# A change to a kernel

A Trainium2 kernel in raw Bass. Each change is traced through the code before it is run; then its result is given, and at the end why.

## The inputs

From the reference program:

~~~python
D_MODEL = 1024
BATCH = 1
SEQ = 256
DEPTH = 2
HEAD_DIM = 64
ROPE_THETA = 500000.0
ROT_DIM = HEAD_DIM // 4
GRID_W = 64
EPS = 1e-6
NEG_INF = -1e30
QBLK = 128
A_HEADS = 3 * D_MODEL // (4 * HEAD_DIM)
A_WIDTH = A_HEADS * HEAD_DIM
A_PATTERNS = ((128, 1), (512, 4), (2048, 16))
B_GROUP_DIM = 64
B_GROUPS = D_MODEL // (4 * B_GROUP_DIM)
B_WIDTH = B_GROUPS * B_GROUP_DIM
B_CHUNK = 128
EVEN_IN = 3 * A_WIDTH + 2 * B_WIDTH
C_HEADS = D_MODEL // (2 * HEAD_DIM)
C_Q_RANK = D_MODEL // 4
C_KV_RANK = D_MODEL // 8
C_NOPE = HEAD_DIM
C_ROPE = HEAD_DIM // 2
C_V = HEAD_DIM
D_HEADS = D_MODEL // (2 * HEAD_DIM)
D_KV_HEADS = 2
D_GROUP = D_HEADS // D_KV_HEADS
D_THETA = 10000.0
ODD_IN = C_Q_RANK + C_KV_RANK + C_ROPE + (D_HEADS + 2 * D_KV_HEADS) * HEAD_DIM
N_EXPERTS = 16
EC_FACTOR = 2
EXPERT_FF = 512
N_Q_HEADS = 8
N_KV_HEADS = 2
GROUP = N_Q_HEADS // N_KV_HEADS
WINDOW = 128
ATTN_BLOCK = WINDOW
Q_WIDTH = N_Q_HEADS * HEAD_DIM
KV_WIDTH = N_KV_HEADS * HEAD_DIM
def setup_inputs(seed=0):
    out = dict(first_inputs(seed))
    for name, value in second_inputs(seed + 1).items():
        if name != "x":
            out[name + "_2"] = value
    return out
def setup_inputs(seed=0):
    import zlib
    import numpy as np
    out = dict(_drawn_inputs(seed))
    spreads = {}
    factors = {'even_gmlp_norm': 2.966,
     'even_b_spatial': 2.881,
     'odd_cq_norm': 8.0,
     'odd_ckv_norm': 8.0,
     'odd_dq_norm': 8.0,
     'odd_dk_norm': 8.0,
     'norm_ffn1_2': 4.677,
     'norm_mix_2': 3.495,
     'norm_ffn2_2': 5.541,
     'attn_sinks_2': 18.126,
     'conv_ln_g_2': 22.343,
     'conv_ln_b_2': 23.126,
     'gate_a_b_2': 51.319,
     'gate_x_b_2': 33.801,
     'norm_final_2': 22.141,
     'conv_b_b_2': 8.0,
     'lru_conv_b_2': 4.944,
     'rel_bias_2': 3.226}
    for name, (base, spread) in spreads.items():
        noise = np.random.default_rng([zlib.crc32(name.encode()), seed]).standard_normal(out[name].shape)
        drawn = base * np.exp(spread * noise) if base else spread * noise
        out[name] = jnp.asarray(drawn.astype(out[name].dtype))
    for name, factor in factors.items():
        out[name] = (out[name] * factor).astype(out[name].dtype)
    return out
~~~

## The kernel

This version passes the check below. Parts that the changes do not touch are left out, as marked.

~~~python
from contextlib import ExitStack
import concourse.bass as bass
import numpy as np
from concourse import mybir
F32 = mybir.dt.float32
F32R = mybir.dt.float32r
BF16 = mybir.dt.bfloat16
ACT = mybir.ActivationFunctionType
ALU = mybir.AluOpType
AX = mybir.AxisListType
P = 128
T = 256
NT = T // P
D = 1024
KD = D // P
SLOT = 4096
RING = 6
EPS, LN_EPS = 1e-6, 1e-5
OFF = -1e30
E, CAP = 16, 32
GRP = P // CAP
FF = 2816
FT = FF // P
UNITS = 3 * FT
UNIT = SLOT // 4
SPLIT = 4
HD = 64
A_HEADS, C_HEADS, G_HEADS, S_HEADS = 12, 8, 8, 8
C_DIM = 96
KW = 31
LW = 4
STAGES = [("a_in", 6), ("a_out", 2), ("moe0", 3 * E), ("c_in", 3), ("c_up", 1), ("c_out", 2), ("moe1", 3 * E),
          ("ffn0", 17), ("s_in", 4), ("s_out", 2), ("ffn1", 17), ("ffn2", 17), ("r_in", 4), ("r_gate", 1),
          ("r_out", 2), ("ffn3", 17)]
START, N_SLOTS = {}, 0
# ... lines 36 to 38 left out
PARAMS = [("gains", 10 * KD), ("router", 2 * KD * E), ("gmlp", 256), ("wsT", 4 * P), ("bs", 4), ("cgain", 3),
          ("dgain", 640), ("sinks", 8), ("relb", 8), ("convw", 4 * KW), ("convb", 4), ("lng", 512), ("lnb", 512),
          ("rconvw", KD * LW), ("rconvb", KD), ("gab", KD), ("gxb", KD), ("lam", KD)]
CONSTS = [("ident", P), ("flip", P), ("band", 2 * T), ("ropeA", 4 * 16), ("ropeC", 4 * 32), ("ropeD", 4 * 64),
          ("iota", CAP), ("half", 32)]
def columns(parts):
    at, out = 0, {}
    for name, n in parts:
        out[name] = (at, at + n)
        at += n
    return out, at
PCOL, NPARAM = columns(PARAMS)
CCOL, NCONST = columns(CONSTS)
SPAN = 512
def build(nc, stream, params, consts, buckets, final_rows, x_in, out, debug):
    ctx = ExitStack()
    with ctx:
        def sb(name, shape, dt=F32):
            return ctx.enter_context(nc.sbuf_tensor(name, shape, dt))
        def sem(name):
            return ctx.enter_context(nc.semaphore(name))
# ... lines 60 to 62 left out
        xn = sb("xn", [P, NT, D])
# ... lines 64 to 71 left out
        stat = sb("stat", [P, 256])
        ones = sb("ones", [E, T])
        bank = [ctx.enter_context(nc.psum_tensor(f"bank{i}", [P, 512], F32)) for i in range(8)]
        spread = nc.dram_tensor("spread", [8, SPAN], F32)
        def pc(name):
            return par[:, PCOL[name][0]:PCOL[name][1]]
        def cc(name):
            return con[:, CCOL[name][0]:CCOL[name][1]]
        ident, flip = cc("ident"), cc("flip")
        gains = pc("gains").rearrange("p (n k) -> p n k", k=KD)
        W = work
        def region(at, shape):
            n = int(np.prod(shape))
            ap = W[:, at:at + n]
            if len(shape) == 2:
                return ap.rearrange("p (a b) -> p a b", a=shape[0])
            if len(shape) == 3:
                return ap.rearrange("p (a b c) -> p a b c", a=shape[0], b=shape[1])
            return ap
        def part(name, base, at, shape):
            return nc.alloc_sbuf_tensor_at(name, [P] + shape, F32R, offset=base + 4 * at)
        hT_hi = part("hT_hi", hT_base, 0, [KD, T])
        norm_lo, cat_lo = part("norm_lo", cat_base, 0, [KD, T]), part("cat_lo", xn_base, 0, [KD, T])
        act_hi, act_lo = part("act_hi", work_base, 3072, [2, T]), part("act_lo", work_base, 3584, [2, T])
        unit_hi, unit_lo = part("unit_hi", work_base, 5632, [SPLIT, UNIT]), part("unit_lo", work_base, 9728, [SPLIT, UNIT])
        TMP = 14848 - 3072
        probs = region(TMP, (3, NT * T))
        probsT = region(TMP + 2048, (2, 512))
        const_in = sem("const_in")
        params_in = sem("params_in")
        x_loaded = sem("x_loaded")
        slot_in = [sem(f"slot_in{i}") for i in range(RING)]
        slot_used = [sem(f"slot_used{i}") for i in range(RING)]
        x_ready = sem("x_ready")
        pow_ready = sem("pow_ready")
        sq_done = sem("sq_done")
        power_in = sem("power_in")
        power_out = sem("power_out")
        xn_done = sem("xn_done")
        turned = sem("turned")
        turn_out = [sem("turn_out_act"), sem("turn_out_dve")]
        turn_src = sem("turn_src")
        proj_done = [sem("proj0_done"), sem("proj1_done")]
        proj_free = [sem("proj0_free"), sem("proj1_free")]
        dve_step = sem("dve_step")
        gelu_done = sem("gelu_done")
        gating_in = sem("gating_in")
        gating_done = sem("gating_done")
# ... lines 120 to 140 left out
        unit_used = sem("unit_used")
# ... lines 142 to 165 left out
        def ge(eng, s, v):
            if v > 0:
                eng.wait_ge(s, v)
        def slot(n):
            return ring[:, n % RING, :]
        def loaded(eng, n):
            eng.wait_ge(slot_in[n % RING], 16 * (n // RING + 1))
        def used(eng, n):
            eng.wait_ge(slot_used[n % RING], n // RING + 1)
        def release(ins, n):
            ins.then_inc(slot_used[n % RING], 1)
        dve_steps = [0]
        def step(eng, ins):
            ins.then_inc(dve_step, 1)
            dve_steps[0] += 1
            eng.wait_ge(dve_step, dve_steps[0])
        NORMS = [0, 1, 2, 3, 5, 6, 7, 8, 9, 10]
        FINALS = [4, 11]
        def norm_groups(q):
            groups = []
            for b in range(4):
                pieces = [(xn[:, t, (2 * b + kk) * P:(2 * b + kk + 1) * P], kk * T + t * P, P, P)
                          for kk in range(2) for t in range(NT)]
                outs = [(hT[:, 2 * b + kk, :], (P, kk * T, T), gains[:, q, 2 * b + kk:2 * b + kk + 1])
                        for kk in range(2)]
                groups.append((pieces, outs))
            return groups
        def cat_groups():
            groups = []
            for b in range(4):
                pieces = [(cat[:, t, (2 * b + kk) * P:(2 * b + kk + 1) * P], kk * T + t * P, P, P)
                          for kk in range(2) for t in range(NT)]
                groups.append((pieces, [(hT[:, 2 * b:2 * b + 2, :].rearrange("p a b -> p (a b)"), (P, 0, 512), None)]))
            return groups
        def pair_groups(blocks):
            groups = []
            for i in range(0, len(blocks), 2):
                pieces, outs = [], []
                for kk, (src, rows, dst) in enumerate(blocks[i:i + 2]):
                    pieces += [(src(t), kk * T + t * P, rows, P) for t in range(NT)]
                    outs.append((dst, (rows, kk * T, T), None))
                groups.append((pieces, outs))
            return groups
        uA = region(0, (NT, FF))
        qkA = region(5632, (12, T))
        A_GROUPS = pair_groups([(lambda t, b=b: uA[:, t, b * P:(b + 1) * P], P, qkA[:, b, :]) for b in range(12)])
# ... lines 212 to 274 left out
        TURNS, TURN_AT = [], {}
# ... lines 276 to 282 left out
        SPLIT_TURNS = ("n0", "cat_a", "n2", "cat_c", "n4", "cat_s", "n6", "n7", "n9")
        TURN_DONE, totals = [], {}
        for name, (first, end) in TURN_AT.items():
            for g in range(first, end):
                signal = turn_lo if name in SPLIT_TURNS else turn_out[g % 2]
                totals[signal.name] = totals.get(signal.name, 0) + 1
                TURN_DONE.append((signal, totals[signal.name]))
        def turn_pe(pe, name, lo=0, hi=None):
            first, end = TURN_AT[name]
            for g in range(first + lo, end if hi is None else first + hi):
                if g >= 4:
                    pe.wait_ge(*TURN_DONE[g - 4])
                for src, at, rows, cols in TURNS[g][0]:
                    last = nc.tensor.transpose(bank[g % 4][0:rows, at:at + cols], src, ident)
                last.then_inc(turned, 1)
        def turn_evac(eng, which, name):
            for g in range(*TURN_AT[name]):
                if g % 2 != which:
                    continue
                eng.wait_ge(turned, g + 1)
                for dst, (rows, at, n), gain in TURNS[g][1]:
                    src = bank[g % 4][0:rows, at:at + n]
                    if which == 0:
                        last = nc.scalar.activation(dst, src, ACT.Copy, scale=1.0 if gain is None else gain)
                    elif gain is None:
                        last = nc.vector.tensor_copy(dst, src)
                    else:
                        last = nc.vector.tensor_scalar(dst, src, gain, None, ALU.mult)
                last.then_inc(turn_out[which], 1)
        def split_evac(eng, which, name, j):
            g = TURN_AT[name][0] + j
            if which == 0:
                eng.wait_ge(turned, g + 1)
            else:
                eng.wait_ge(turn_hi, TURN_DONE[g][1])
            low = cat_lo if name.startswith("cat") else norm_lo
            for kk in range(2):
# ... lines 320 to 330 left out
        def turns_out(eng, name):
            first, end = TURN_AT[name]
            for g in range(max(first, end - 2), end):
                eng.wait_ge(*TURN_DONE[g])
        def gate_unit(f):
            return max(3 * f - 1, 0)
        def up_unit(f):
            return max(3 * f, 1)
        def down_unit(f):
            return min(3 * f + 4, UNITS - 1)
        PASS = 8
        PASS_UNITS = 3 * PASS
        STAGE_UNITS = {"a_in": 24, "a_out": 8, "c_in": 12, "c_out": 8, "ffn0": UNITS, "s_out": 8, "ffn1": UNITS,
                       "ffn2": UNITS, "ffn3": UNITS}
        def slot_end(name, u):
            return u % 4 == 3 or u == STAGE_UNITS[name] - 1
        def low_count(name, u):
            return sum(1 for i in range(u + 1) if not slot_end(name, i))
        UNIT_BASE, LOW_BASE = {}, {}
# ... lines 350 to 352 left out
        def raw_unit(name, u):
            return slot(START[name] + u // 4)[:, (u % 4) * UNIT:(u % 4 + 1) * UNIT]
        def split_high(act, name, u, it=0):
            n = START[name] + u // 4
            if u % 4 == 0:
                act.wait_ge(slot_in[n % RING], 16 * (n // RING + 1) + 16 * it)
            if u >= SPLIT:
                act.wait_ge(unit_used, UNIT_BASE[name] + u - SPLIT + 1 + PASS_UNITS * it)
            nc.scalar.activation(unit_hi[:, u % SPLIT, :], raw_unit(name, u), ACT.Copy).then_inc(hi_done, 1)
        def split_low(v, name, u, it=0):
            n = START[name] + u // 4
            v.wait_ge(hi_done, UNIT_BASE[name] + u + 1 + PASS_UNITS * it)
            low = nc.vector.tensor_tensor(unit_lo[:, u % SPLIT, :], raw_unit(name, u),
                                          unit_hi[:, u % SPLIT, :].bitcast(F32), ALU.subtract)
            low.then_inc(slot_used[n % RING] if slot_end(name, u) else lo_done, 1)
        def high_ready(pe, name, u, it=0):
            pe.wait_ge(hi_done, UNIT_BASE[name] + u + 1 + PASS_UNITS * it)
        def low_ready(pe, name, u, it=0):
            n = START[name] + u // 4
            if slot_end(name, u):
                pe.wait_ge(slot_used[n % RING], n // RING + 1 + it)
            else:
                pe.wait_ge(lo_done, LOW_BASE[name] + low_count(name, u) + (PASS_UNITS - RING) * it)
        PROJ, PROJ_AT = [], {}
        SPLIT_PROJ = {"a_in": "n0", "a_out": "cat_a", "c_in": "n2", "c_out": "cat_c", "s_out": "cat_s"}
        def plain(n, width, last=True):
            w = slot(n).rearrange("p (k n) -> p k n", k=KD)
            return (n, KD, lambda k: w[:, k, 0:width], lambda k, t: hT[:, k, t * P:(t + 1) * P], width, last)
        def up(n, tiles, first, base, stride, width, last):
            return (n, tiles, lambda k: slot(n)[:, base + k * stride:base + k * stride + width],
                    lambda k, t: cT[:, first + k, t * P:(t + 1) * P], width, last)
        def stage(name, items):
            PROJ_AT[name] = (len(PROJ), len(PROJ) + len(items))
            PROJ.extend(items)
# ... lines 387 to 399 left out
        LAST_ADDS = {PROJ_AT[s][1] - 1 for s in ("a_out", "c_out", "s_out", "r_out")}
        def split_stage(m):
            for name in SPLIT_PROJ:
                first, end = PROJ_AT[name]
                if first <= m < end:
                    return name, m - first
            return None
        def late_up(m):
            return PROJ_AT["c_up"][0] + 2 <= m < PROJ_AT["c_up"][1]
        def proj_bank(m, t):
            return bank[(4 if split_stage(m) or late_up(m) else 0) + 2 * t + m % 2]
        def freed(m, t):
            return sum(1 for i in range(m + 1) if not (t == 1 and i in LAST_ADDS))
        def proj_pe(pe, name):
            for m in range(*PROJ_AT[name]):
                n, tiles, rhs, lhs, width, last_use = PROJ[m]
                loaded(pe, n)
                for t in range(NT):
                    if m >= 2 and not late_up(m):
                        ge(pe, proj_free[t], freed(m - 2, t))
                    for k in range(tiles):
                        mm = nc.tensor.matmul(proj_bank(m, t)[:, 0:width], lhs(k, t), rhs(k),
                                              start=(k == 0), stop=(k == tiles - 1))
                    if t == 1 and last_use:
                        release(mm, n)
                    else:
                        mm.then_inc(proj_done[t], 1)
        def split_proj_pe(pe, name):
            first, end = PROJ_AT[name]
            turns = TURN_AT[SPLIT_PROJ[name]][0]
            left_lo = cat_lo if SPLIT_PROJ[name].startswith("cat") else norm_lo
            for m in range(first, end):
                width = PROJ[m][4]
                for t in range(NT):
                    if m >= 2:
                        ge(pe, proj_free[t], freed(m - 2, t))
                for j in range(4):
                    u = 4 * (m - first) + j
                    high = unit_hi[:, u % SPLIT, :].rearrange("p (k c) -> p k c", k=2)
                    low = unit_lo[:, u % SPLIT, :].rearrange("p (k c) -> p k c", k=2)
                    if m == first:
                        pe.wait_ge(*TURN_DONE[turns + j])
                    high_ready(pe, name, u)
                    for kk in range(2):
                        for t in range(NT):
                            for left in (hT_hi, left_lo):
# ... lines 446 to 449 left out
                    for kk in range(2):
                        for t in range(NT):
                            mm = nc.tensor.matmul(proj_bank(m, t)[:, 0:width], hT_hi[:, 2 * j + kk, t * P:(t + 1) * P],
                                                  low[:, kk, 0:width], start=False, stop=(j == 3 and kk == 1),
                                                  skip_group_check=True)
                    mm.then_inc(unit_used, 1)
        def split_proj(eng, which, name, dst=None, midway=None):
            first, end = PROJ_AT[name]
# ... lines 458 to 463 left out
            for m in range(first, end):
# ... lines 465 to 467 left out
                if dst is not None:
                    proj_copy_one(eng, m, which, dst(m - first))
        def proj_out(eng, m, t):
            if split_stage(m):
                name, c = split_stage(m)
                eng.wait_ge(unit_used, UNIT_BASE[name] + 4 * c + 4)
            elif t == 1 and PROJ[m][5]:
                used(eng, PROJ[m][0])
            else:
                eng.wait_ge(proj_done[t], sum(1 for i in range(m + 1)
                                              if not (t == 1 and PROJ[i][5]) and split_stage(i) is None))
        def proj_copy_one(eng, m, t, dst):
            proj_out(eng, m, t)
            src = proj_bank(m, t)[:, 0:PROJ[m][4]]
            if t == 0:
                nc.scalar.activation(dst, src, ACT.Copy).then_inc(proj_free[t], 1)
            else:
                nc.vector.tensor_copy(dst, src).then_inc(proj_free[t], 1)
        def proj_copy(eng, name, t, dst):
            first, end = PROJ_AT[name]
            for m in range(first, end):
                proj_copy_one(eng, m, t, dst(m - first))
        def projected(eng, name):
            m = PROJ_AT[name][1] - 1
            eng.wait_ge(proj_free[0], freed(m, 0))
            eng.wait_ge(proj_free[1], freed(m, 1))
        def residual_add(v, name):
            first, end = PROJ_AT[name]
            for m in range(first, end):
                for t in range(NT):
                    proj_out(v, m, t)
                    xs = x[:, t, (m - first) * 512:(m - first + 1) * 512]
                    add = nc.vector.tensor_tensor(xs, proj_bank(m, t)[:, :], xs, ALU.add)
                    add.then_inc(x_ready if m == end - 1 and t == 1 else proj_free[t], 1)
        X_SOURCE = [(x_loaded, 16), (x_ready, 1), (scatter_added, 4), (x_ready, 2), (scatter_added, 8), (x_ready, 3),
                    (x_ready, 4), (x_ready, 5), (x_ready, 6), (x_ready, 7), (x_ready, 8), (x_ready, 9)]
        POWERS = {name: i for i, name in enumerate(
            ["n0", "gmlp", "n1", "n2", "heads", "n3", "f0", "n4", "n5", "ln", "n6", "n7", "n8", "n9", "f1"])}
        SS, MS, RS = 64, 66, 68
        def norm_act(act, p):
            act.wait_ge(*X_SOURCE[p])
            nc.scalar.activation(xn[:, 0, :], x[:, 0, :], ACT.Square, accum_out=stat[:, SS:SS + 1]).then_inc(sq_done, 1)
        def power_pool(pool, name, src, dst, w):
            pool.wait_ge(power_in, POWERS[name] + 1)
            nc.gpsimd.tensor_tensor(stat[:, dst:dst + w], stat[:, src:src + w], cc("half")[:, 0:w],
                                    ALU.pow).then_inc(power_out, 1)
        def norm_root(v, p, name):
            v.wait_ge(*X_SOURCE[p])
            nc.vector.tensor_tensor_reduce(xn[:, 1, :], x[:, 1, :], x[:, 1, :], 1.0, 0.0, ALU.mult, ALU.add,
                                           stat[:, SS + 1:SS + 2]).then_inc(sq_done, 1)
            v.wait_ge(sq_done, 2 * (p + 1))
            nc.vector.tensor_scalar(stat[:, MS:MS + 2], stat[:, SS:SS + 2], 1.0 / D, EPS, ALU.mult,
                                    ALU.add).then_inc(power_in, 1)
            v.wait_ge(power_out, POWERS[name] + 1)
        def norm_dve(v, p, q):
            norm_root(v, p, f"n{q}")
            for t in range(NT):
                nc.vector.tensor_scalar(xn[:, t, :], x[:, t, :], stat[:, RS + t:RS + t + 1], None,
                                        ALU.mult).then_inc(xn_done, 1)
            if f"n{q}" not in SPLIT_TURNS:
                turn_evac(v, 1, f"n{q}")
        def norm_pe(pe, q):
            pe.wait_ge(xn_done, 2 * (q + 1))
            turn_pe(pe, f"n{q}")
            if f"n{q}" not in SPLIT_TURNS:
                turns_out(pe, f"n{q}")
        def final_norm(v, p, i):
            norm_root(v, p, f"f{i}")
            v.wait_ge(final_in, 16 * (i + 1))
            for t in range(NT):
                last = nc.vector.scalar_tensor_tensor(x[:, t, :], x[:, t, :], stat[:, RS + t:RS + t + 1],
                                                      W[:, 0:D] if i else cat[:, 0, :], ALU.mult, ALU.mult)
            last.then_inc(x_ready, 1)
        def half_rows(h):
            return slice(64 * (h % 2), 64 * (h % 2) + 64)
        band = cc("band")
        HEADS = {
# ... lines 545 to 556 left out
        HEAD_AT = {"a": 0, "c": A_HEADS, "s": A_HEADS + C_HEADS + G_HEADS}
        SINK_NEG = 128
# ... lines 559 to 588 left out
        def attend_act(act, name):
            g0, heads = HEAD_AT[name], HEADS[name]
            for i in range(len(heads) + 2):
# ... lines 592 to 601 left out
                if i >= 2:
                    g = g0 + i - 2
                    act.wait_ge(probs_turned, g + 1)
                    ge(act, heads_done, g - 1)
                    nc.scalar.activation(probsT[:, g % 2, :], bank[6 + g % 2][:, :], ACT.Copy).then_inc(probsT_done, 1)
        def attend_dve(v, name, between=None):
            g0, heads = HEAD_AT[name], HEADS[name]
            for i in range(len(heads) + 3):
# ... lines 610 to 643 left out
                if between is not None:
                    between(i)
        def rope(v, items, half, signal=None, at=TMP):
            temps = []
            for view, cos, sin in items:
# ... lines 649 to 703 left out
        def a_mix_act(act):
            split_proj(act, 0, "a_in", lambda c: uA[:, 0, c * 512:c * 512 + PROJ[PROJ_AT["a_in"][0] + c][4]])
            projected(act, "a_in")
            act.wait_ge(params_in, 16)
            nc.scalar.activation(uA[:, :, 2304:2816], uA[:, :, 2304:2816], ACT.Gelu_apprx_tanh).then_inc(gelu_done, 1)
            turn_evac(act, 0, "a")
            attend_act(act, "a")
            split_proj(act, 0, "a_out")
# ... lines 712 to 784 left out
        def c_mix_act(act):
            split_proj(act, 0, "c_in", lambda c: uC[:, 0, c * 512:c * 512 + PROJ[PROJ_AT["c_in"][0] + c][4]])
            turn_evac(act, 0, "c1")
            proj_copy(act, "c_up", 0, lambda c: (upq[:, 0, 0:512], upq[:, 0, 512:768], upkv[:, 0, 0:512],
                                                 upkv[:, 0, 512:1024])[c])
            turn_evac(act, 0, "c2")
            attend_act(act, "c")
            split_proj(act, 0, "c_out")
# ... lines 793 to 913 left out
            def others():
                for k in range(0, KD, 2):
                    act.wait_ge(route_pe, s + 6 + k)
                    nc.scalar.activation(hsel[:, 1:GRP, k, :], bank[k % 4][:, P:].rearrange("p (g c) -> p g c", g=GRP - 1),
                                         ACT.Copy, scale=gains[:, q, k:k + 1]).then_inc(route_act, 1)
                act.wait_ge(route_pe, s + 14)
                nc.scalar.activation(pcur, bank[0][:, 0:T], ACT.Copy)
                nc.scalar.activation(putT[:, 1, :], bank[0][:, T:2 * T], ACT.Copy).then_inc(route_act, 1)
# ... lines 922 to 939 left out
        def moe_dve(v, l, n0):
# ... lines 941 to 943 left out
            nc.vector.tensor_reduce(stat[:, 72:74], bank[4][:, 0:NT * E].rearrange("p (t e) -> p t e", t=NT), AX.X,
                                    ALU.max, negate=True).then_inc(route_dve, 1)
            v.wait_ge(route_act, a + 1)
            step(v, nc.vector.reciprocal(stat[:, 76:78], stat[:, 74:76]))
# ... lines 948 to 978 left out
            def others():
                for k in range(1, KD, 2):
                    v.wait_ge(route_pe, s + 6 + k)
                    nc.vector.tensor_scalar(hsel[:, 1:GRP, k, :],
                                            bank[k % 4][:, P:].rearrange("p (g c) -> p g c", g=GRP - 1),
                                            gains[:, q, k:k + 1], None, ALU.mult).then_inc(route_dve, 1)
                v.wait_ge(route_pe, s + 15)
                nc.vector.tensor_copy(putT[:, 2:4, :].rearrange("p a b -> p (a b)"),
                                      bank[1][:, :]).then_inc(route_dve, 1)
# ... lines 988 to 1014 left out
        def moe_pool(pool, l):
            pool.wait_ge(route_act, 7 * l + 7)
            pool.wait_ge(route_dve, 11 * l + 11)
            with pool.Fori(1, E // GRP) as g:
                pool.wait_ge(scattered, 4 * l + g + 1)
                nc.gpsimd.tensor_copy(hcur.rearrange("p k c -> p (k c)"), W[:, bass.ds(g * (KD * P), KD * P)])
                nc.gpsimd.tensor_copy(pcur, W[:, bass.ds(g * T + 6144, T)]).then_inc(staged, 1)
        FFN_TURNS = {"ffn0": "n4", "ffn1": "n6", "ffn2": "n7", "ffn3": "n9"}
        def ffn_pe(pe, i):
            base, name = FT * i, f"ffn{i}"
            turns = TURN_AT[FFN_TURNS[name]][0]
            def hidden(f, u, at, it):
# ... lines 1027 to 1030 left out
                for k in range(KD):
                    if u == 0 and k % 2 == 0:
                        pe.wait_ge(*TURN_DONE[turns + k // 2])
                    nc.tensor.matmul(out, high[:, k, :], hT_hi[:, k, :], start=(k == 0), stop=False)
                    nc.tensor.matmul(out, high[:, k, :], norm_lo[:, k, :], start=False, stop=False)
                low_ready(pe, name, u, it)
                for k in range(KD):
                    mm = nc.tensor.matmul(out, low[:, k, :], hT_hi[:, k, :], start=False, stop=(k == KD - 1))
                mm.then_inc(unit_used, 1)
            def gate_up(f, it=0):
                if f >= 4:
                    pe.wait_ge(ffn_act, base + f - 3 + PASS * it)
                hidden(f, gate_unit(f), 0, it)
                hidden(f, up_unit(f), T, it)
            def down(f, it=0):
                u = down_unit(f)
                high_ready(pe, name, u, it)
                pe.wait_ge(ffn_act, base + f + 1 + PASS * it)
                for j in range(4):
                    t, half = j // 2, j % 2
                    for left in (act_hi, act_lo):
                        nc.tensor.matmul(bank[j][:, :], left[:, f % 2, t * P:(t + 1) * P],
                                         unit_hi[:, u % SPLIT, half * 512:(half + 1) * 512],
                                         start=(f == 0 and left is act_hi), stop=False, skip_group_check=True)
                low_ready(pe, name, u, it)
                for j in range(4):
                    t, half = j // 2, j % 2
                    mm = nc.tensor.matmul(bank[j][:, :], act_hi[:, f % 2, t * P:(t + 1) * P],
                                          unit_lo[:, u % SPLIT, half * 512:(half + 1) * 512], start=False,
                                          stop=(f == FT - 1), skip_group_check=True)
                mm.then_inc(unit_used, 1)
            gate_up(0)
            gate_up(1)
            down(0)
            with pe.Fori(0, 2) as it:
                for f in range(2, 2 + PASS):
                    gate_up(f, it)
                    down(f - 1, it)
            for f in range(2 + 2 * PASS, FT):
# ... lines 1070 to 1072 left out
        def ffn_act_engine(act, i):
            base, name = FT * i, f"ffn{i}"
            def tile(f, it=0):
                if f + 1 < FT:
                    split_high(act, name, gate_unit(f + 1), it)
                    split_high(act, name, up_unit(f + 1), it)
                split_high(act, name, down_unit(f), it)
                act.wait_ge(unit_used, UNIT_BASE[name] + up_unit(f) + 1 + PASS_UNITS * it)
                if f >= 2:
                    act.wait_ge(ffn_act, base + f - 1 + PASS * it)
                nc.scalar.activation(silu_f[:, f % 2, :], bank[4 + f % 4][:, 0:T], ACT.Silu).then_inc(ffn_silu, 1)
# ... lines 1084 to 1094 left out
        def ffn_dve(v, i):
            base, name = FT * i, f"ffn{i}"
            def tile(f, it=0):
                if f + 1 < FT:
                    split_low(v, name, gate_unit(f + 1), it)
                    split_low(v, name, up_unit(f + 1), it)
                split_low(v, name, down_unit(f), it)
                v.wait_ge(ffn_silu, base + f + 1 + PASS * it)
                if f >= 2:
                    v.wait_ge(unit_used, UNIT_BASE[name] + down_unit(f - 2) + 1 + PASS_UNITS * it)
                up = bank[4 + f % 4][:, T:2 * T]
                nc.vector.tensor_tensor(act_f[:, f % 2, :], silu_f[:, f % 2, :], up, ALU.mult).then_inc(ffn_product, 1)
                nc.vector.tensor_tensor(act_hi[:, f % 2, :], silu_f[:, f % 2, :], up, ALU.mult).then_inc(ffn_product, 1)
                v.wait_ge(ffn_product, 2 * (base + f + 1) + 2 * PASS * it)
                nc.vector.tensor_tensor(act_lo[:, f % 2, :], act_f[:, f % 2, :], act_hi[:, f % 2, :].bitcast(F32),
                                        ALU.subtract).then_inc(ffn_act, 1)
            for j in range(4):
                if j < 2:
                    split_low(v, name, j)
                split_evac(v, 1, FFN_TURNS[name], j)
            tile(0)
            tile(1)
            with v.Fori(0, 2) as it:
                for f in range(2, 2 + PASS):
                    tile(f, it)
            for f in range(2 + 2 * PASS, FT):
                tile(f)
            v.wait_ge(unit_used, UNIT_BASE[name] + UNITS)
            for j in range(4):
                t, half = j // 2, j % 2
                xs = x[:, t, half * 512:(half + 1) * 512]
                last = nc.vector.scalar_tensor_tensor(xs, bank[j][:, :], 0.5, xs, ALU.mult, ALU.add)
            last.then_inc(x_ready, 1)
        conv_bank = [bank[(TURN_AT["cat_s"][0] + 2 + t) % 4] for t in range(NT)]
        TAPS = [(j, 2 * pair + c) for pair in range(2) for j in range(KW) for c in range(2)]
        def s_mix_pe(pe):
            n0 = START["s_in"]
            pe.wait_ge(bucket_in, 32)
            nc.tensor.matmul(bank[0][0:8, :], pc("relb")[0:32, :], onehot, start=True, stop=True).then_inc(spread_done, 1)
            places = [(n0, 0, P), (n0, 2 * P, 3 * P), (n0 + 1, 0, P), (n0 + 1, 2 * P, 3 * P)]
            for c, (n, av, ag) in enumerate(places):
                if c % 2 == 0:
                    loaded(pe, n)
                w = slot(n).rearrange("p (k c) -> p k c", k=KD)
                for at, col in ((0, av), (T, ag)):
                    for k in range(KD):
                        mm = nc.tensor.matmul(bank[4 + c][:, at:at + T], w[:, k, col:col + P], hT[:, k, :],
                                              start=(k == 0), stop=(k == KD - 1))
                if c % 2 == 0:
                    mm.then_inc(wide_done, 1)
                else:
                    release(mm, n)
            pe.wait_ge(spread_ready, 1)
            proj_pe(pe, "s_in")
            pe.wait_ge(rows_in, 32)
            pe.wait_ge(wide_act, 4)
            pe.wait_ge(wide_dve, 4)
            for h in range(S_HEADS):
                ge(pe, bias_out, h - 3)
                nc.tensor.matmul(bank[4 + h % 4][:, :], flip, rows_s[:, h, :], start=True,
                                 stop=True).then_inc(bias_done, 1)
            pe.wait_ge(turn_src, 5)
            turn_pe(pe, "s1")
            turns_out(pe, "s1")
            pe.wait_ge(bias_out, S_HEADS)
            attend_pe(pe, "s")
            pe.wait_ge(conv_done, 1)
            for t in range(NT):
                for c in range(4):
                    mm = nc.tensor.transpose(conv_bank[t][:, c * P:(c + 1) * P], conv_s[c][:, t * P:(t + 1) * P], ident)
            mm.then_inc(conv_turned, 1)
            pe.wait_ge(cat_done, HEAD_AT["s"] + S_HEADS)
            turn_pe(pe, "cat_s", 0, 2)
            pe.wait_ge(conv_cat, 1)
            turn_pe(pe, "cat_s", 2, 4)
            split_proj_pe(pe, "s_out")
        def s_mix_act(act):
# ... lines 1172 to 1175 left out
            for t in range(NT):
                src = bass.AP(tensor=spread, offset=P - P * t, ap=[[1, P], [SPAN, S_HEADS], [1, T]])
                act.dma_start(rows_s[:, :, t * T:(t + 1) * T], src).then_inc(rows_in, 16)
            for c in range(4):
                if c % 2 == 0:
# ... lines 1181 to 1186 left out
            for h in range(S_HEADS):
                act.wait_ge(bias_done, h + 1)
                nc.scalar.activation(bias_s[:, h, :], bank[4 + h % 4][:, :], ACT.Copy).then_inc(bias_out, 1)
            turn_evac(act, 0, "s1")
            attend_act(act, "s")
            def conv_silu():
                act.wait_ge(ln_done, 1)
                nc.scalar.activation(cat[:, :, 512:1024], cat[:, :, 512:1024], ACT.Silu).then_inc(conv_cat, 1)
            split_proj(act, 0, "s_out", midway=conv_silu)
        def s_mix_dve(v):
            v.wait_ge(x_ready, 4)
            step(v, nc.vector.tensor_scalar(stat[:, SINK_NEG:SINK_NEG + 8], pc("sinks"), -1.0, None, ALU.mult))
            nc.vector.memset(gluf, 0.0)
# ... lines 1200 to 1202 left out
            def gated(c):
                v.wait_ge(wide_act, c + 1)
                nc.vector.tensor_tensor(glu[:, c, KW - 1:], gate_s[:, c % 2, :], bank[4 + c][:, 0:T],
                                        ALU.mult).then_inc(wide_dve, 1)
            convw = pc("convw").rearrange("p (c j) -> p c j", c=4)
            def taps(first, end):
                for i in range(first, end):
                    j, c = TAPS[i]
# ... lines 1211 to 1242 left out
            nc.vector.tensor_scalar(stat[:, 80:84], stat[:, 148:152], LN_EPS, None, ALU.add).then_inc(power_in, 1)
            v.wait_ge(power_out, POWERS["ln"] + 1)
            ct = cat[:, :, 512:1024]
            for t in range(NT):
# ... lines 1247 to 1295 left out
        def r_mix_act(act):
            n0 = START["r_in"]
            act.wait_ge(rec_dve, 1)
            nc.scalar.activation(stat[:, 176:184], stat[:, 168:176], ACT.Exp).then_inc(rec_act, 1)
            act.wait_ge(rec_dve, 2)
            nc.scalar.activation(stat[:, 192:200], stat[:, 184:192], ACT.Ln).then_inc(rec_act, 1)
            for g in range(2):
                r_gelu_act(act, g)
        def r_gelu_act(act, g):
            if g % 2:
                used(act, START["r_in"] + 2 + g // 2)
            else:
                act.wait_ge(wide_done, 5 + g // 2)
            nc.scalar.activation(gate_r[:, 2 * g:2 * g + 2, :].rearrange("p a b -> p (a b)"), bank[g][:, :],
                                 ACT.Gelu_apprx_tanh).then_inc(wide_act, 1)
        def r_gates_act(act):
# ... lines 1312 to 1323 left out
            act.wait_ge(rec_act, 12)
            nc.scalar.activation(spare, dec, ACT.Square).then_inc(rec_act, 1)
            act.wait_ge(rec_dve, 4)
            nc.scalar.activation(tnh, tnh, ACT.Sqrt, scale=-1.0).then_inc(rec_act, 1)
            for g in range(2, 4):
                r_gelu_act(act, g)
        def r_mix_dve(v):
            n0 = START["r_in"]
            v.wait_ge(x_ready, 7)
            e, u, ln, d, z = stat[:, 176:184], stat[:, 184:192], stat[:, 192:200], stat[:, 200:208], stat[:, 208:216]
            step(v, nc.vector.tensor_scalar(d, lam, -1.0, None, ALU.mult))
# ... lines 1335 to 1391 left out
        def _(sp):
# ... lines 1393 to 1406 left out
            for n in range(turns * RING, N_SLOTS):
                sp.wait_ge(slot_used[n % RING], n // RING)
                sp.dma_start(ring[:, n % RING, :], stream[n, :, :]).then_inc(slot_in[n % RING], 16)
            sp.wait_ge(x_ready, 10)
            sp.dma_start(out.rearrange("(t p) d -> p t d", p=P), x[:, :, :]).then_inc(stored, 16)
            sp.wait_ge(stored, 16)
        @block.scalar
        def _(act):
            def save(p):
                if debug is not None:
                    act.wait_ge(*X_SOURCE[p])
                    act.dma_start(debug[p].rearrange("(t p) d -> p t d", p=P), x[:, :, :]).then_inc(stored, 16)
                    act.wait_ge(stored, 16 * (p + 1))
            def norm(p, q):
                save(p)
                norm_act(act, p)
                if f"n{q}" not in SPLIT_TURNS:
                    turn_evac(act, 0, f"n{q}")
            norm(0, 0)
            act.wait_ge(const_in, 32)
            a_mix_act(act)
            norm(1, 1)
            moe_act(act, 0, START["moe0"])
            norm(2, 2)
            c_mix_act(act)
# ... lines 1432 to 1438 left out
            ffn_act_engine(act, 0)
            act.wait_ge(*X_SOURCE[6])
            act.dma_start(onehot, buckets[0:32, :]).then_inc(bucket_in, 16)
            act.dma_start(off_mask, buckets[32:40, :]).then_inc(bucket_in, 16)
# ... lines 1443 to 1450 left out
            r_gates_act(act)
            act.wait_ge(*X_SOURCE[10])
            act.dma_start(W[:, 0:D], bass.AP(tensor=final_rows.tensor, offset=D, ap=[[0, P], [1, D]]))\
               .then_inc(final_in, 16)
# ... lines 1455 to 1485 left out
        def _(pool):
            pool.wait_ge(const_in, 32)
            for name in POWERS:
                src, dst, w = {"gmlp": (80, 104, 8), "heads": (80, 104, 24), "ln": (80, 104, 4)}.get(name, (MS, RS, 2))
                power_pool(pool, name, src, dst, w)
                if name == "n1":
                    moe_pool(pool, 0)
                if name == "n3":
                    moe_pool(pool, 1)
        @block.tensor
        def _(pe):
# ... lines 1497 to 1516 left out
            ffn_pe(pe, 3)
def rope_table(pos, width, theta):
    half = width // 2
    inv = np.power(np.float32(theta), -np.arange(half, dtype=np.float32) * np.float32(2.0 / width)).astype(np.float32)
    ang = pos.astype(np.float32)[:, None] * inv[None, :]
    cos, sin = np.cos(ang).astype(np.float32), np.sin(ang).astype(np.float32)
    return np.concatenate([cos, cos], 1), np.concatenate([-sin, sin], 1)
def constant_columns():
    pos = np.arange(T)
    def tiles(a):
        return a.reshape(NT, P, -1).transpose(1, 0, 2).reshape(P, -1)
    def table(pairs):
        cos, sin = (np.concatenate([pair[i] for pair in pairs], 1) for i in range(2))
        return np.concatenate([tiles(cos), tiles(sin)], 1)
# ... lines 1531 to 1534 left out
    parts = {
        "ident": np.eye(P), "flip": np.eye(P)[::-1], "band": tiles(band),
        "ropeA": table([rope_table(pos, 16, 500000.0)]), "ropeC": table([rope_table(pos, 32, 500000.0)]),
        "ropeD": table([rope_table(pos // 64, 32, 10000.0), rope_table(pos % 64, 32, 10000.0)]),
        "iota": np.tile(np.arange(CAP), (P, 1)), "half": np.full((P, 32), -0.5),
    }
    return np.concatenate([parts[name].reshape(P, n) for name, n in CONSTS], 1).astype(np.float32)
def bucket_rows():
    dist = 255 - np.arange(SPAN)
    n = np.maximum(dist, 0)
    nf = np.maximum(n, 16).astype(np.float32)
    large = 16 + (np.log(nf / np.float32(16)) / np.float32(np.log(8.0)) * np.float32(16)).astype(np.int32)
    bucket = np.where(n < 16, n, np.minimum(large, 31))
    onehot = (bucket[None, :] == np.arange(32)[:, None]).astype(np.float32)
    window = np.where((dist >= 0) & (dist < 128), 0.0, OFF).astype(np.float32)
    return np.concatenate([onehot, np.tile(window, (8, 1))], 0)
def by_tile(v):
    return v.reshape(-1, P).T
def rows(v):
    return np.broadcast_to(v.reshape(1, -1), (P, v.size))
# ... lines 1555 to 1575 left out
    def put(n, pieces):
        w, at = s[n].reshape(P, KD, 512), 0
        for m in pieces:
            w[:, :, at:at + m.shape[1]] = m.reshape(KD, P, -1).transpose(1, 0, 2)
            at += m.shape[1]
    def wide(name, m):
        for c in range(0, m.shape[1], 512):
            put(START[name] + c // 512, [m[:, c:c + 512]])
    def experts(name, l):
        for e in range(E):
            n = START[name] + 3 * e
            for m, w in enumerate((i["moe_w_gate"][l, e], i["moe_w_up"][l, e])):
                for half in range(2):
                    s[n + half].reshape(P, 4, 2, 512)[:, :, m] = w[512 * half:512 * half + 512].reshape(4, P, 512)\
                        .transpose(1, 0, 2)
            s[n + 2].reshape(P, 4, D)[:] = i["moe_w_down"][l, e].reshape(4, P, D).transpose(1, 0, 2)
    def ffn(name, g, u, d):
        cut = lambda m, f: m[:, f * P:(f + 1) * P].reshape(KD, P, P).transpose(1, 0, 2).reshape(P, UNIT)
        units = []
        for f in range(FT):
            units += [cut(g, f), cut(u, f)] + ([d[(f - 1) * P:f * P]] if f else [])
        units.append(d[(FT - 1) * P:])
        for n, m in enumerate(units):
            s[START[name] + n // 4][:, (n % 4) * UNIT:(n % 4 + 1) * UNIT] = m
# ... lines 1600 to 1628 left out
DEBUG = False
def kernel(**inputs):
# ... lines 1631 to 1639 left out
    args = {name: nc.dram_tensor(name, a.shape, mybir.dt.from_np(a.dtype), kind="ExternalInput").ap()
            for name, a in arrays.items()}
    out = nc.dram_tensor("out", (T, D), F32, kind="ExternalOutput").ap()
    debug = [nc.dram_tensor(f"debug{p}", (T, D), F32, kind="ExternalOutput").ap() for p in range(12)] if DEBUG else None
# ... lines 1644 to 1649 left out
~~~

## The check

Each version is built for the chip and then run in the instruction-level simulator with its race detector on. The run must end, and the outputs must be finite and agree with the reference within bounds. A version can fail by a data race, a semaphore race, a deadlock, NaN or inf, wrong values, a read of memory that it has not written, or a refusal by the build. The simulator fills memory that was never written with NaN and refuses most reads of bytes that still belong to an earlier tile. The race detector takes semaphore waits and drains, with what follows from them, as order. Queue order serves between TensorE's matmuls and transposes, except in the row-tile case below; on another engine it does not order a compute instruction's write after an earlier compute instruction's read, whatever the distance. It also counts as data races, when nothing orders them, two engines on one PSUM bank and 32-partition quadrant, reads included; two matmuls from different row tiles of one tiling mode into one bank and quadrant; and two Pool instructions in which different Q7 cores both read or both write the same 16 partitions, the cores being counted from each operand's start partition. A wait on an engine's compute instruction covers its earlier compute instructions. Most reads of SBUF or PSUM bytes last written under another tensor's name are refused, padding included.

## Change 1, to the kernel above

~~~diff
--- before.py
+++ after.py
@@ -103,11 +103,12 @@
         slot_in = [sem(f"slot_in{i}") for i in range(RING)]
         slot_used = [sem(f"slot_used{i}") for i in range(RING)]
         x_ready = sem("x_ready")
-        pow_ready = sem("pow_ready")
+        x_half = sem("x_half")
+        tail_done = sem("tail_done")
         sq_done = sem("sq_done")
         power_in = sem("power_in")
         power_out = sem("power_out")
-        xn_done = sem("xn_done")
+        xn_done = [sem("xn0_done"), sem("xn1_done")]
         turned = sem("turned")
         turn_out = [sem("turn_out_act"), sem("turn_out_dve")]
         turn_src = sem("turn_src")
@@ -409,7 +410,7 @@
         def proj_bank(m, t):
             return bank[(4 if split_stage(m) or late_up(m) else 0) + 2 * t + m % 2]
         def freed(m, t):
-            return sum(1 for i in range(m + 1) if not (t == 1 and i in LAST_ADDS))
+            return sum(1 for i in range(m + 1) if not (i in LAST_ADDS and (t == 1 or split_stage(i))))
         def proj_pe(pe, name):
             for m in range(*PROJ_AT[name]):
                 n, tiles, rhs, lhs, width, last_use = PROJ[m]
@@ -433,6 +434,26 @@
                 for t in range(NT):
                     if m >= 2:
                         ge(pe, proj_free[t], freed(m - 2, t))
+                if m in LAST_ADDS:
+                    for t in range(NT):
+                        for j in range(4):
+                            u = 4 * (m - first) + j
+                            high = unit_hi[:, u % SPLIT, :].rearrange("p (k c) -> p k c", k=2)
+                            low = unit_lo[:, u % SPLIT, :].rearrange("p (k c) -> p k c", k=2)
+                            high_ready(pe, name, u)
+                            low_ready(pe, name, u)
+                            for kk in range(2):
+                                for left, right in ((hT_hi, high), (left_lo, high), (hT_hi, low)):
+                                    mm = nc.tensor.matmul(proj_bank(m, t)[:, 0:width],
+                                                          left[:, 2 * j + kk, t * P:(t + 1) * P], right[:, kk, 0:width],
+                                                          start=(j == 0 and kk == 0 and right is high and left is hT_hi),
+                                                          stop=(j == 3 and kk == 1 and right is low),
+                                                          skip_group_check=True)
+                            if t == 1:
+                                mm.then_inc(unit_used, 1)
+                        if t == 0:
+                            mm.then_inc(tail_done, 1)
+                    continue
                 for j in range(4):
                     u = 4 * (m - first) + j
                     high = unit_hi[:, u % SPLIT, :].rearrange("p (k c) -> p k c", k=2)
@@ -495,18 +516,31 @@
             first, end = PROJ_AT[name]
             for m in range(first, end):
                 for t in range(NT):
-                    proj_out(v, m, t)
+                    early = m == end - 1 and t == 0 and split_stage(m) is not None
+                    if early:
+                        v.wait_ge(tail_done, TAILS.index(name) + 1)
+                    else:
+                        proj_out(v, m, t)
                     xs = x[:, t, (m - first) * 512:(m - first + 1) * 512]
                     add = nc.vector.tensor_tensor(xs, proj_bank(m, t)[:, :], xs, ALU.add)
-                    add.then_inc(x_ready if m == end - 1 and t == 1 else proj_free[t], 1)
+                    if early:
+                        add.then_inc(x_half, 1)
+                    else:
+                        add.then_inc(x_ready if m == end - 1 and t == 1 else proj_free[t], 1)
         X_SOURCE = [(x_loaded, 16), (x_ready, 1), (scatter_added, 4), (x_ready, 2), (scatter_added, 8), (x_ready, 3),
                     (x_ready, 4), (x_ready, 5), (x_ready, 6), (x_ready, 7), (x_ready, 8), (x_ready, 9)]
+        TAILS = ["a_out", "c_out", "ffn0", "s_out", "ffn1", "ffn2", "ffn3"]
+        X_HALF = {1: 1, 3: 2, 6: 3, 7: 4, 8: 5, 9: 6, 11: 7}
         POWERS = {name: i for i, name in enumerate(
             ["n0", "gmlp", "n1", "n2", "heads", "n3", "f0", "n4", "n5", "ln", "n6", "n7", "n8", "n9", "f1"])}
         SS, MS, RS = 64, 66, 68
-        def norm_act(act, p):
-            act.wait_ge(*X_SOURCE[p])
-            nc.scalar.activation(xn[:, 0, :], x[:, 0, :], ACT.Square, accum_out=stat[:, SS:SS + 1]).then_inc(sq_done, 1)
+        def norm_act(act, p, name=None):
+            act.wait_ge(*((x_half, X_HALF[p]) if p in X_HALF else X_SOURCE[p]))
+            squares = W[:, D:2 * D]
+            nc.scalar.activation(squares, x[:, 0, :], ACT.Square, accum_out=stat[:, SS:SS + 1]).then_inc(sq_done, 1)
+            if name is not None:
+                act.wait_ge(power_out, POWERS[name] + 1)
+                nc.scalar.activation(xn[:, 0, :], x[:, 0, :], ACT.Copy, scale=stat[:, RS:RS + 1]).then_inc(xn_done[0], 1)
         def power_pool(pool, name, src, dst, w):
             pool.wait_ge(power_in, POWERS[name] + 1)
             nc.gpsimd.tensor_tensor(stat[:, dst:dst + w], stat[:, src:src + w], cc("half")[:, 0:w],
@@ -521,14 +555,20 @@
             v.wait_ge(power_out, POWERS[name] + 1)
         def norm_dve(v, p, q):
             norm_root(v, p, f"n{q}")
-            for t in range(NT):
-                nc.vector.tensor_scalar(xn[:, t, :], x[:, t, :], stat[:, RS + t:RS + t + 1], None,
-                                        ALU.mult).then_inc(xn_done, 1)
+            nc.vector.tensor_scalar(xn[:, 1, :], x[:, 1, :], stat[:, RS + 1:RS + 2], None, ALU.mult).then_inc(xn_done[1], 1)
             if f"n{q}" not in SPLIT_TURNS:
                 turn_evac(v, 1, f"n{q}")
         def norm_pe(pe, q):
-            pe.wait_ge(xn_done, 2 * (q + 1))
-            turn_pe(pe, f"n{q}")
+            first, end = TURN_AT[f"n{q}"]
+            for t in range(NT):
+                pe.wait_ge(xn_done[t], q + 1)
+                for g in range(first, end):
+                    if t == 0 and g >= 4:
+                        pe.wait_ge(*TURN_DONE[g - 4])
+                    for src, at, rows, cols in TURNS[g][0][t::NT]:
+                        last = nc.tensor.transpose(bank[g % 4][0:rows, at:at + cols], src, ident)
+                    if t == NT - 1:
+                        last.then_inc(turned, 1)
             if f"n{q}" not in SPLIT_TURNS:
                 turns_out(pe, f"n{q}")
         def final_norm(v, p, i):
@@ -1046,6 +1086,18 @@
                 u = down_unit(f)
                 high_ready(pe, name, u, it)
                 pe.wait_ge(ffn_act, base + f + 1 + PASS * it)
+                if f == FT - 1:
+                    low_ready(pe, name, u, it)
+                    for j in range(4):
+                        t, half = j // 2, j % 2
+                        for left, right in ((act_hi, unit_hi), (act_lo, unit_hi), (act_hi, unit_lo)):
+                            mm = nc.tensor.matmul(bank[j][:, :], left[:, f % 2, t * P:(t + 1) * P],
+                                                  right[:, u % SPLIT, half * 512:(half + 1) * 512], start=False,
+                                                  stop=(right is unit_lo), skip_group_check=True)
+                        if j == 1:
+                            mm.then_inc(tail_done, 1)
+                    mm.then_inc(unit_used, 1)
+                    return
                 for j in range(4):
                     t, half = j // 2, j % 2
                     for left in (act_hi, act_lo):
@@ -1057,7 +1109,7 @@
                     t, half = j // 2, j % 2
                     mm = nc.tensor.matmul(bank[j][:, :], act_hi[:, f % 2, t * P:(t + 1) * P],
                                           unit_lo[:, u % SPLIT, half * 512:(half + 1) * 512], start=False,
-                                          stop=(f == FT - 1), skip_group_check=True)
+                                          stop=False, skip_group_check=True)
                 mm.then_inc(unit_used, 1)
             gate_up(0)
             gate_up(1)
@@ -1119,12 +1171,15 @@
                     tile(f, it)
             for f in range(2 + 2 * PASS, FT):
                 tile(f)
-            v.wait_ge(unit_used, UNIT_BASE[name] + UNITS)
-            for j in range(4):
-                t, half = j // 2, j % 2
-                xs = x[:, t, half * 512:(half + 1) * 512]
-                last = nc.vector.scalar_tensor_tensor(xs, bank[j][:, :], 0.5, xs, ALU.mult, ALU.add)
-            last.then_inc(x_ready, 1)
+            for t in range(NT):
+                if t == 0:
+                    v.wait_ge(tail_done, TAILS.index(name) + 1)
+                else:
+                    v.wait_ge(unit_used, UNIT_BASE[name] + UNITS)
+                for half in range(2):
+                    xs = x[:, t, half * 512:(half + 1) * 512]
+                    last = nc.vector.scalar_tensor_tensor(xs, bank[2 * t + half][:, :], 0.5, xs, ALU.mult, ALU.add)
+                last.then_inc(x_ready if t else x_half, 1)
         conv_bank = [bank[(TURN_AT["cat_s"][0] + 2 + t) % 4] for t in range(NT)]
         TAPS = [(j, 2 * pair + c) for pair in range(2) for j in range(KW) for c in range(2)]
         def s_mix_pe(pe):
@@ -1419,7 +1474,7 @@
                     act.wait_ge(stored, 16 * (p + 1))
             def norm(p, q):
                 save(p)
-                norm_act(act, p)
+                norm_act(act, p, f"n{q}")
                 if f"n{q}" not in SPLIT_TURNS:
                     turn_evac(act, 0, f"n{q}")
             norm(0, 0)
~~~

### Trace

1. Hunks in order.
   - Semaphores: `pow_ready` goes. `x_half` and `tail_done` come. `xn_done` becomes a list of two.
   - `freed`: skips t=0 of the last add in split stages.
   - `split_proj_pe`: a t-outer loop for the last item, banks 4..7, `tail_done`, `unit_used`.
   - `residual_add`: early wait on `tail_done`, increments `x_half`.
   - `norm_act`: squares go to `W[:, D:2*D]`; ACT also writes `xn[:, 0, :]`.
   - `norm_dve`: writes only `xn[:, 1, :]`.
   - `norm_pe`: two passes over the turn groups, banks 0..3.
   - `ffn_pe.down`: reordered for f=21, banks 0..3.
   - `ffn_dve`: adds split by t.
   - `norm`: passes the name.

2. Semaphore budget. Two removed and four added is a net +2. Whether a left-out line uses `pow_ready` is not visible.

3. `freed` against increments. `residual_add` sends the add to `x_half` when m is the last item, t=0 and the stage is split (a_out, c_out, s_out). `freed` excludes exactly `i in LAST_ADDS and (t == 1 or split_stage(i))`. `split_stage` returns a non-empty tuple, which is true, or None. For r_out it is None, so t=0 still increments `proj_free[0]` and is still counted. Counts match in all four stages.

4. Last split item, a_out, m=first+1. Units u=4..7 occupy slots 0..3. Does t=0 need a unit whose slot is freed only at t=1? `split_high` for u=7 waits `unit_used >= base + 4`, and units 0..3 were released by the first item. No unit beyond 7 exists, since `STAGE_UNITS` says 8. No cycle. At t=1 `low_ready` repeats a wait already satisfied.

5. Flags. `start` holds only for j=0, kk=0, `right is high`, `left is hT_hi`; the third pair has `low`, so one start opens each bank. `proj_bank(m, 0)` is 4+m%2 and `proj_bank(m, 1)` is 6+m%2. While PE fills the t=1 bank, DVE reads the t=0 bank: distinct banks, no collision. `unit_used` gains four at t=1, as `proj_out` expects. `TURN_DONE` waits happened at the first item, and the last item is never the first.

6. `tail_done` order. `TAILS` lists a_out 1, c_out 2, ffn0 3, s_out 4, ffn1 5, ffn2 6, ffn3 7; the stages run in that order, one PE increment each. The X_HALF keys 1, 3, 6, 7, 8, 9, 11 are the points after those stages: `X_SOURCE[6]` is `x_ready` 4 after ffn0, `X_SOURCE[10]` is 8 after r_out, rightly absent. `x_half` rises on a DVE add whose earlier t=0 add is covered by the same wait.

7. FFN, f=21. `start=False`, with f=0 having opened the banks. j=0,1 write banks 0,1, then `tail_done`; j=2,3 write banks 2,3, then `unit_used`. The Trainium skill's TensorE page says matmuls complete in program order, so the increment at j=1 covers bank 0. DVE reads `bank[2 * t + half]`: 0,1 after `tail_done`; 2,3 after `UNIT_BASE + UNITS`. The arithmetic keeps the same three products. `stop=False` on earlier f changes no data. The left-out tail of `ffn_pe` presumably calls `down(FT - 1)`; the call itself is not printed.

8. Early ACT work against PE still running. Would the Copy into `xn[:, 0, :]` overwrite `cat_lo`, which lies at `xn_base` and is still read at t=1? The Copy waits `power_out >= POWERS[name] + 1`. Pool raises that after `power_in`, which DVE raises after `v.wait_ge(*X_SOURCE[p])`, which follows the t=1 add and therefore PE's last matmul. Closed. DVE's square into `xn[:, 1, :]` has the same wait ahead of it.

9. The square itself runs before that, into W columns 1024..2047. PE's remaining reads in the tail are `act_hi`/`act_lo` (3072..4095), `unit_hi` (5632..9727), `unit_lo` (9728..13823), plus `hT_hi` and `cat_lo` elsewhere. None overlap. uA's old reads in that range end before PE turns the cat tiles, and ACT's wait descends from PE's tail. Moe's Pool copies of W at g=1 precede `scatter_added` through `staged`. The final-gain DMA takes `W[:, 0:D]`, columns 0..1023, disjoint. The addresses of `onehot`, `off_mask`, `silu_f` and `act_f` are left out. `onehot` is loaded behind `X_SOURCE[6]`, next to norm p=6, so an overlap there would race; no printed line shows one.

10. `sq_done` with an ACT that starts earlier. Could ACT's increment for p+1 satisfy DVE's wait for p? ACT's p+1 square needs `x_half` or `x_ready`, raised by DVE after its own wait for p. No. The `stat[:, SS]` overwrite is likewise after DVE's read. Pool's next write to `stat[:, RS]` follows ACT's Copy through `xn_done[0]`, PE, `turned` and DVE.

11. ACT's wait for `power_out`: does anyone upstream need ACT meanwhile? DVE needs the square, already issued; Pool needs only DVE. No cycle. Finals pass no name: p=4 and p=11 do only the square. Final DVE writes to x come after `sq_done`, so after ACT's read.

12. `norm_pe`. Each `TURNS[g][0]` is kk0t0, kk0t1, kk1t0, kk1t1; `[t::NT]` with NT=2 picks the right two. Four groups use four distinct banks. The `TURN_DONE[g - 4]` wait comes at t=0 before each bank's first write, and `turned` rises once per group, at t=1, when both passes are in. Banks 0..3 were last read by the FFN adds, which DVE finished before `power_in`, hence before `xn_done[0]`. Each `xn_done[t]` is q+1 at norm q: one increment per norm. `ident` is covered because Pool waits `const_in` first.

13. ACT's new read of `x[:, 0, :]` against the next DVE residual write: Copy, `xn_done[0]`, PE, `turned`, evacuation, projection, add. Ordered. The new ACT operands are fp32 in SBUF with a [P, 1] scale, which the ScalarE page allows.

14. Weighing. Counts, banks and flags all close. The riskiest access is the early square into `W[:, D:2*D]`; the printed offsets of the PE operands keep it apart. The neighbouring hazard, the `xn` write over `cat_lo`, is closed by `act.wait_ge(power_out, POWERS[name] + 1)`. What remains is the unseen placement of small W buffers. The forecast is a pass.

Verdict before the run: it passes the check (chance of passing: 84 in 100).

### Result

The version passed the check.

## Why change 1 passed

A near version read memory that it had not written, or went out of bounds:

~~~text
RuntimeError: Attempt to read data for sbuf tensor cat_lo_51 (id: 18) accessed memory that's potentially conflicting with
  - xn (line 57, 
~~~

From that version to this one:

~~~diff
--- before.py
+++ after.py
@@ -537,5 +537,6 @@
         def norm_act(act, p, name=None):
             act.wait_ge(*((x_half, X_HALF[p]) if p in X_HALF else X_SOURCE[p]))
-            nc.scalar.activation(xn[:, 0, :], x[:, 0, :], ACT.Square, accum_out=stat[:, SS:SS + 1]).then_inc(sq_done, 1)
+            squares = W[:, D:2 * D]
+            nc.scalar.activation(squares, x[:, 0, :], ACT.Square, accum_out=stat[:, SS:SS + 1]).then_inc(sq_done, 1)
             if name is not None:
                 act.wait_ge(power_out, POWERS[name] + 1)
~~~

The weak point is the early square in `norm_act`. ACT now waits only `x_half` after a_out, c_out and s_out, while PE may still run the t=1 half of the last item. In all three that half reads `cat_lo`, which starts at `xn_base`. It holds 8 × 256 = 2048 words per partition, exactly the 2 × 1024 of `xn`; `xn[:, 0, :]` is its k tiles 0 to 3.

`squares = W[:, D:2 * D]` keeps the throwaway output in columns 1024..2047. The tail's printed W operands lie elsewhere: `act_hi`/`act_lo` in 3072..4095, `unit_hi` and `unit_lo` in 5632..13823.

The near version wrote the square to `xn[:, 0, :]`. Its message names a read of `cat_lo` on memory conflicting with `xn`, which is the check's rule on bytes last written under another tensor's name. The stage is not printed. Before the change the same write was safe because ACT waited `x_ready` at those points, raised after the t=1 add and so after PE's last read.

The later Copy into `xn[:, 0, :]` is kept right by `act.wait_ge(power_out, POWERS[name] + 1)`, because `power_in` follows DVE's wait on `X_SOURCE`.

On a chip. No chip run of this version is shown, and a pass in the simulator leaves that open.

The trace in hindsight. The forecast was right. Steps 8 and 9 decided it: the Copy waits for `power_out`, and the square lands in W clear of PE's operands.

Step 10 is false in "ACT's p+1 square needs `x_half` or `x_ready`": for points 2 and 4, absent from `X_HALF`, the wait is `scatter_added` at 4 and 8. Those increments are in left-out lines, so the step did not close them; the run reported no race there.

Step 12's "Banks 0..3 were last read by the FFN adds" is too general. It holds only for the norms that follow an FFN, n5, n7 and n8; n1, for one, follows a_out, whose adds read banks 4..7, and there the printed `TURN_DONE[g - 4]` wait covers the evacuations of the cat turns.

Step 7's "presumably calls `down(FT - 1)`" is a guess. Step 9 left the placement of `onehot`, `off_mask`, `silu_f` and `act_f` open, and its order through `staged` rests on unprinted `moe` lines. The pass settles these for the checker.

To carry over. When a wait is weakened so that an engine starts before another engine's tail ends, check every output of the moved instruction, throwaway ones included, against the aliases that the tail still reads, here `xn` over `cat_lo`.
